# A change to a kernel

A Trainium2 kernel in raw Bass. Each change is traced through the code before it is run; then its result is given, and at the end why.

## The inputs

From the reference program:

~~~python
D_MODEL = 1024
BATCH = 1
SEQ = 512
DEPTH = 2
HG_HEADS = 4
HG_DK = 128
HG_DV = 128
HG_WIDTH = HG_HEADS * HG_DK
HG_CHUNK = 64
AT_HEADS = 8
AT_KV_HEADS = 2
AT_HEAD_DIM = 64
AT_WIDTH = AT_HEADS * AT_HEAD_DIM
AT_KV_WIDTH = AT_KV_HEADS * AT_HEAD_DIM
WINDOW = 128
ATT_BLOCK = 128
N_BRANCH = 2
D_FF = 2816
N_NORMS = 6
EPS = 1e-6
IN_SIZES = (HG_WIDTH, HG_WIDTH, HG_WIDTH, HG_WIDTH,
            AT_WIDTH, AT_KV_WIDTH, AT_KV_WIDTH, D_MODEL, D_MODEL)
D_IN = sum(IN_SIZES)
IN_SPLITS = tuple(int(v) for v in np.cumsum(IN_SIZES)[:-1])
D_BRANCH = 512
D_MIX = 3 * D_BRANCH
A_HEADS = 4
A_QK_DIM = 64
A_V_DIM = 2 * A_QK_DIM
A_QK_COLS = A_HEADS * 2 * A_QK_DIM
A_V_COLS = A_HEADS * A_V_DIM
B_HEADS = 4
B_QK_DIM = 64
B_V_DIM = 128
B_QK_COLS = B_HEADS * B_QK_DIM
B_V_COLS = B_HEADS * B_V_DIM
RET_CHUNK = 128
ROPE_BASE = 10000.0
C_GROUPS = 4
C_GROUP_DIM = D_BRANCH // C_GROUPS
POOL_WINDOWS = (2, 4, 8, 16)
NUM_BUCKETS = 32
MAX_DISTANCE = 128
Q_BLOCK = 128
def setup_inputs(seed=0):
    out = dict(first_inputs(seed))
    for name, value in second_inputs(seed + 1).items():
        if name != "x":
            out[name + "_2"] = value
    return out
def setup_inputs(seed=0):
    import zlib
    import numpy as np
    out = dict(_drawn_inputs(seed))
    spreads = {}
    factors = {'attn_sinks': 2.673, 'diff_subln_w_2': 5.914, 'pool_scale_2': 2.741, 'rel_bias_2': 5.241}
    for name, (base, spread) in spreads.items():
        noise = np.random.default_rng([zlib.crc32(name.encode()), seed]).standard_normal(out[name].shape)
        drawn = base * np.exp(spread * noise) if base else spread * noise
        out[name] = __import__('jax').numpy.asarray(drawn.astype(out[name].dtype))
    for name, factor in factors.items():
        out[name] = (out[name] * factor).astype(out[name].dtype)
    return out
~~~

## The kernel

This version passes the check below. Parts that the changes do not touch are left out, as marked.

~~~python
from contextlib import ExitStack, contextmanager
import numpy as np
import concourse.bass as bass
from concourse import mybir
F32 = mybir.dt.float32
F16 = mybir.dt.float16
I8 = mybir.dt.int8
ALU = mybir.AluOpType
ACT = mybir.ActivationFunctionType
AX = mybir.AxisListType
P = 128
T = 512
D = 1024
KD = D // P
DEPTH = 2
FF = 2816
KF = FF // P
EPS = 1e-6
NB = T // P
HG_HEADS = 4
LEVELS = (64, 32, 16, 8, 4, 2, 1)
AT_HEADS = 8
WSCALE = 1024.0
ASCALE = 64.0
DS = 1.0 / (WSCALE * ASCALE)
N_CONST = 16 * 2
SLOT = 2048
C_GN2, C_GN4, C_GNEXT, C_HG, C_SINK, C_LB, C_OMLB, NP1 = 0, 8, 16, 24, 25, 33, 37, 41
K_DIST, K_COS, K_SIN, K_REL, K_EDGE, NK = 0, 256, 768, 1280, 2176, 2240
C_NEXT2, C_SUBLN, C_PSCALE, C_LAMI, C_OMLAMI, C_DECAY, C_DL, NP2 = 0, 8, 9, 13, 14, 15, 23, 279
A_HEADS = B_HEADS = 4
# ... lines 32 to 38 stand in the diff
HT = T // 2
# ... lines 40 to 48 stand in the diff
MIX2_COL = dict(aq=0, ak=512, av=1024, ag=1536, bq=2048, bk=2304, bv=2560, bg=3072, cu=3584, cg=4096)
MIX2_UNITS = len(MIX2_ORDER)
MIX2_SLOTS = consecutive((0, 0, 0, 1) + (2,) * 14)
RET_SLOT, POOL_SLOT = 19, 28
POOL_ORDER = (0, 2, 3, 1)
RET_ORDER = ((0, 1, 2, 3), (0, 2, 3, 1))
DOWN = (3, 3, 4, 4, 4, 4)
DOWN_FIRST = (0, 3, 6, 10, 14, 18)
# ... lines 57 to 70 stand in the diff
            lev_pre=32, lev_exp=32, lev_done=32, off_done=4, o_done=4, o_ss=4, o_rt=4, o_rc=4, o_rb=4, sc_done=8, mx_ready=8, ex_done=8, pt_done=8,
            at_done=8, at_hi=8, s_clear=1, g_ready=2, lev_ready=32, lev_taken=32, off_taken=4, o_sq=4, o_ready=4, at_ready=8, p_ready=8, pt_ready=8, m_ready=8)
PER2 = dict(split=24, land0=32 * 12, land1=32 * 12, hi_split=24, unit_done=23, evac=MIX2_DVE, evac_a=MIX2_ACT, pre_act=2, act_done=2, y_park=4, y_done=4,
            dec_pre=4, dec_done=4, sc_done=16, mx_ready=16, ex_done=16, p_ready=16, pt_done=16,
            pt_ready=16, o_rc=8, o_done=8, o_sq=8, o_ss=8, o_rt=8, o_rb=8, o_cp=8, m_ready=12, rot_ready=2, rot_land=64, dup_land=32, ret_done=16, ret_ready=16, pw_land=16,
            pool_sum=1, pool_in=4, pool_done=4, pool_free=1, x_ready=4, rx=4, xn_ready=4, tp_done=8, hh_ready=8, h_ready=8)
SET_UP = dict(pre_act=PER1["pre_act"] + 1, act_done=PER1["act_done"] + 1)
LAST2 = dict(hi_split=21, land0=32 * 10, land1=32 * 11, gp_land=16)
class Tally:
    def __init__(self, **start):
        self.base, self.n, self.l, self.per, self.j, self.jper = dict(start), {}, 0, {}, 0, {}
    def next(self, name, by=1):
        self.n[name] = self.n.get(name, 0) + by
        return self.now(name)
    def now(self, name):
        v = self.base.get(name, 0) + self.n.get(name, 0)
        if self.per.get(name):
            v = self.l * self.per[name] + v
        if self.jper.get(name):
            v = self.j * self.jper[name] + v
        return v
    def at(self, name, count):
        return self.now(name) - self.n.get(name, 0) + count
# ... lines 94 to 105 left out
    def steps(self, reg, count, per):
        start = dict(self.n)
# ... lines 108 to 113 left out
def attn_steps(quarter):
    return [(step, at.index(quarter)) for step, at in sorted(enumerate(ATTN_STEPS), reverse=True) if quarter in at]
def build_program(nc, a, out):
    with ExitStack() as ctx:
# ... lines 118 to 144 left out
        arena = sb("arena", [P, 26048])
# ... lines 146 to 164 left out
        hq, hk, hG, hV, hgs = f32(0, 4, T), f32(8, 4, T), f32(16, 4, T), f32(24, NB, T), f32(32, 4, T)
        aq, ak, av = f32(40, 4, T), f32(48, T), f32(50.5, NB, P)
# ... lines 167 to 199 left out
        land = [sem("land0"), sem("land1")]
        hi_split = sem("hi_split")
        split = sem("split")
        unit_done = sem("unit_done")
        evac = sem("evac")
        evac_a = sem("evac_a")
        pre_act = sem("pre_act")
        act_done = sem("act_done")
        a_ready = sem("a_ready")
# ... lines 209 to 281 left out
        def _(sp):
# ... lines 283 to 294 left out
            def slot_free():
                sp.wait_ge(split, t.next("split"))
            def post_gain(src):
                sp.dma_start(gp[:], src).then_inc(gp_land, 16)
            def down_slot(s, src, first, n, cols):
                slot_free()
                half(s, 0, src[:, first:first + 2, cols], 2, HD)
                half(s, 2 * HD, src[:, first + 2:first + n, cols], n - 2, HD)
            def ffn(l, which):
                with sp.Fori(0, KF // 2) as j, t.steps(j, KF // 2, dict(split=2)):
                    for s in range(2):
                        col = bass.ds(j * 256 + s * P, P)
                        slot_free()
                        half(s, 1024, wg[which][l, :, :, col], KD, P)
                        half(s, 0, wu[which][l, :, :, col], KD, P)
                for i in range(12):
                    cols = slice((i // 6) * HD, (i // 6 + 1) * HD)
                    down_slot(i % 2, wd[which][l], DOWN_FIRST[i % 6], DOWN[i % 6], cols)
                    if i == 1:
                        post_gain(a["post_gains"][l, 2 * which])
            for b in range(2):
                sp.dma_start(x[:, b], x_in[:, b]).then_inc(x_land[b], 16)
            for l in range(DEPTH):
                with t.layers(0, PER1, 1):
# ... lines 319 to 325 stand in the diff
                    for n in range(4):
                        slot_free()
                        for e, w in enumerate((w_bh, w_ba)):
                            half(n % 2, e * 1024, w[l, :, :, n * 256:(n + 1) * 256], 4, 256)
                    for n in range(4):
                        down_slot(n % 2, w_out[l], 4 * (n % 2), 4, slice((n // 2) * HD, (n // 2 + 1) * HD))
                        if n == 1:
                            post_gain(a["post_gains"][l, 1])
                    ffn(l, 1)
            for l in range(DEPTH):
                with t.layers(0, PER2, 1):
                    for n, (kind, part) in enumerate(MIX2_ORDER):
                        first = MIX2_COL[kind] + part * 256
                        slot_free()
                        for e in range(2):
                            half(n % 2, e * 1024, w_in2[l, :, 4 * e:4 * e + 4, first:first + 256], 4, 256)
                        if l == 0 and n == 3:
                            sp.wait_ge(spread, 16 * A_HEADS)
                            sp.wait_ge(tp_done, 8 + 24 * DEPTH)
                            for hd in range(A_HEADS):
                                sp.dma_start(toep[:, hd], bass.AP(rel_copies.tensor, hd * P * 2 * T + P - 1, [[2 * T - 1, P], [1, TW]])).then_inc(toep_land, 16)
# ... lines 347 to 357 left out
        def _(pe):
            t = Tally(split=2)
# ... lines 360 to 365 left out
            def unit_ready(banks=True):
                pe.wait_ge(split, t.next("split"))
                if banks:
                    pe.wait_ge(evac, t.next("evac"))
# ... lines 370 to 381 left out
            def turned(banks, src, hf, g):
                if g >= 2:
                    pe.wait_ge(h_ready, t.now("h_ready") + 4 * hf + g - 1)
                for c in (2 * g, 2 * g + 1):
                    for i in range(2):
                        at = (c % 2) * HT + i * P
                        last = nc.tensor.transpose(banks[2 * hf + g % 2][:, at:at + P], src[:, 2 * hf + i, c * P:(c + 1) * P], ident[:])
                last.then_inc(tp_done, 1)
            def first_units(banks, at, old, src, by_unit=False):
                def part(i, g, hf):
                    hcol = slice(hf * HT, (hf + 1) * HT)
# ... lines 393 to 399 left out
                t.next("evac", 2)
                pe.wait_ge(split, t.next("split"))
                if by_unit:
                    for g in range(4):
                        pe.wait_ge(h_ready, base + g + 1)
                        part(0, g, 0)
                for g in range(4):
                    if not by_unit:
                        pe.wait_ge(h_ready, base + g + 1)
                        part(0, g, 0)
                    if g == 0:
                        pe.wait_ge(split, t.next("split"))
                    part(1, g, 0)
# ... lines 413 to 417 left out
                for g in range(4):
                    pe.wait_ge(h_ready, base + 5 + g)
                    last = part(0, g, 1)
                    if g == 0:
                        turned(old, src, 1, 3)
                last.then_inc(unit_done, 1)
                for g in range(4):
                    last = part(1, g, 1)
                last.then_inc(unit_done, 1)
# ... lines 427 to 439 left out
            def tail(banks, src, ks, acc, first, last_layer=False):
# ... lines 441 to 448 left out
                token_part(banks[3], 3, 0, ks[0], acc, first, False).then_inc(unit_done, 1)
# ... lines 450 to 457 left out
            def fast_unit(s, banks):
# ... lines 459 to 461 left out
                def part(ps, weight, moving, first):
# ... lines 463 to 478 left out
                pe.wait_ge(split, t.next("split"))
                pe.wait_ge(evac, t.next("evac"))
                part(alpha, gate_low, low(tok0), True).then_inc(prod, 1)
                part(beta, gate_high, high(tok0), True)
                pe.wait_ge(split_s, t.next("split_s"))
                pe.wait_ge(copied, t.next("copied"))
                part(alpha, s2, mixed(1), False).then_inc(prod, 1)
                part(gamma, s1, mixed(0), True).then_inc(prod, 1)
                pe.wait_ge(copied, t.next("copied"))
                part(alpha, s3, mixed(2), False).then_inc(prod, 1)
                pe.wait_ge(copied, t.next("copied"))
                part(gamma, s4, high(tok1), False)
                pe.wait_ge(copied, t.next("copied"))
                part(alpha, up_high, mixed(3), False).then_inc(unit_done, 1)
            def ffn(banks, old, by_unit=False):
                first_units(banks, up_at, old, xn, by_unit)
                for s in range(2):
                    pe.wait_ge(split, t.next("split"))
                    t.next("evac")
# ... lines 498 to 501 left out
                    last.then_inc(unit_done, 1)
                with pe.Fori(0, FAST // 2) as j, t.steps(j, FAST // 2, dict(split=2, evac=2, split_s=2, copied=8)):
# ... lines 504 to 509 left out
                for i in range(10):
                    unit_ready(banks=False)
                    if i < 6:
                        pe.wait_ge(a_ready, t.now("a_ready") + DOWN_FIRST[i] + DOWN[i])
                    if i in (0, 6):
                        pe.wait_ge(evac, t.now("evac") + (2 if i else 1))
# ... lines 516 to 518 left out
                    last.then_inc(unit_done, 1)
                tail(old, xn, (slot_ks(4), slot_ks(5)), acc, False)
                t.next("a_ready", KF)
# ... lines 522 to 531 left out
            def diag_scores(hd):
                pe.wait_ge(lev_taken, t.next("lev_taken"))
                for b in range(NB):
                    c = slice(b * P, (b + 1) * P)
                    last = nc.tensor.matmul(pm[1][:, c], hk[:, hd, c], hq[:, hd, c], start=True, stop=True)
# ... lines 537 to 561 left out
            def attn_scores(h):
# ... lines 563 to 566 left out
                elif h == 1:
# ... lines 568 to 571 left out
                for c in range(4):
                    r = slice(64 * (c % 2), 64 * (c % 2) + 64)
                    keys = ak if c % 2 == kv else ak_other
                    last = nc.tensor.matmul(pm[2 * kv + c % 2][:, (c // 2) * 256:(c // 2) * 256 + w],
                                            aq[r, 2 * kv + c // 2, n * P:(n + 1) * P], keys[r, (n + 1) * P - w:(n + 1) * P], start=True, stop=True)
# ... lines 577 to 585 left out
            def attn_out(h):
# ... lines 587 to 589 left out
                for c in range(4):
                    r = slice((c % 2) * 64, (c % 2) * 64 + 64)
                    for kb in range(nk):
                        last = nc.tensor.matmul(pm[2 * kv][r, (c // 2) * P:(c // 2 + 1) * P],
                                                av[:, n + 1 - nk + kb, kv * 64:kv * 64 + 64], PT[:, 4 * kv + c, kb * P:(kb + 1) * P],
                                                start=kb == 0, stop=kb == nk - 1)
                last.then_inc(at_done, 1)
            def mixer_slot(q):
                hd, step = divmod(q, 5)
                if step == 0 and 1 <= hd <= HG_HEADS:
                    head_out(hd - 1)
                if step == 1 and 1 <= hd <= HG_HEADS:
                    head_norm()
                if step == 2 and 1 <= hd <= HG_HEADS:
                    head_scale(pm[3])
                if hd < HG_HEADS:
                    if step < 4:
                        level_scores(2 * step)
                    if step < 3:
                        level_scores(2 * step + 1)
                    if step == 3:
                        diag_scores(hd)
                    if step == 4:
                        off_scores(hd)
# ... lines 614 to 624 left out
            def token_unit(s, width, blocks=range(NB)):
                for b in blocks:
                    c = slice(b * P, (b + 1) * P)
                    ps = pu[2 * s + b // 2][:, (b % 2) * 256:(b % 2) * 256 + width]
                    for k in range(KD):
                        at = (k // 4) * 4 * width + (k % 4) * width
                        w1, w2 = w_hi[:, s, at:at + width], w_lo[:, s, at:at + width]
                        last = product(ps, h_hi[:, k, c], h_lo[:, k, c], w1, w2, k == 0, k == KD - 1)
                return last
            def mixer():
                first_v, first_a = t.now("evac") + 2, t.now("evac_a")
                def mix_banks_free(n):
                    by_act, by_dve = evacuated(n - 1, True), evacuated(n - 1, False)
                    if by_act:
                        pe.wait_ge(evac_a, first_a + by_act)
                    if by_dve:
                        pe.wait_ge(evac, first_v + by_dve)
                t.next("evac", MIX_DVE - 2)
                t.next("evac_a", MIX_ACT)
                first_units(set_a, in_at, set_b, xn)
                for n, (kind, _) in list(enumerate(MIX_ORDER))[2:]:
                    s = n % 2
# ... lines 647 to 655 stand in the diff
                            last = col_half(s, i // 2, 256, range(4 * (i % 2), 4 * (i % 2) + 4))
                            if i == 3:
                                last.then_inc(unit_done, 1)
                            if i % 2 and slots:
                                mixer_slot(slots.pop(0))
                            attn(4 * (n - ATTN_UNIT) + i - 1)
                    else:
                        col_half(s, 0, 256)
                        if len(slots) > 1:
                            mixer_slot(slots.pop(0))
                        col_half(s, 1, 256).then_inc(unit_done, 1)
                    for q in slots:
                        mixer_slot(q)
                t.next("o_ready", HG_HEADS)
                branch = (([v[:] for v in ohg_hi], [v[:] for v in ohg_lo], pu),
                          ([oat_hi[:, c] for c in range(4)], [oat_lo[:, c] for c in range(4)], pm))
                def branch_part(n, br, e):
                    s = n % 2
                    r_hi, r_lo, banks = branch[br]
                    for k in range(4):
                        at = br * 1024 + k * 256 + e * P
                        last = product(banks[2 * s + e][:], *weights(s, at), r_hi[k], r_lo[k], k == 0, k == 3)
                    return last
                for quarter, (n, e) in enumerate(((0, 0), (0, 1), (1, 0), (1, 1)), 4 * (MIX_UNITS - ATTN_UNIT) - 1):
                    if e == 0:
                        unit_ready()
                        pe.wait_ge(evac_a, first_a + MIX_ACT - 1 + n)
# ... lines 683 to 686 left out
                for n in range(4):
# ... lines 688 to 692 left out
                    branch_part(n, 1, 1).then_inc(unit_done, 1)
# ... lines 694 to 696 left out
                for i in range(2):
                    unit_ready(banks=False)
                    if i == 0:
                        pe.wait_ge(evac, t.now("evac") + 1)
# ... lines 701 to 704 left out
                    last.then_inc(unit_done, 1)
                pe.wait_ge(evac, t.now("evac") + 2)
# ... lines 707 to 750 left out
            def mixer2_slot(q):
# ... lines 752 to 778 left out
                if 0 <= hd < B_HEADS and step == 1:
                    pe.wait_ge(ret_ready, t.next("ret_ready", NB))
                    if hd % 2 == 0:
                        pe.wait_ge(evac, t.at("evac", 2 + evacuated(MIX2_ORDER.index(("bv", hd // 2)) + 1, False, MIX2_ORDER)))
# ... lines 783 to 794 left out
            def unit_part(kind, s, i):
                if kind in ("av", "bv"):
                    return token_unit(s, 256, (i,))
                return col_half(s, i // 2, 256, range(4 * (i % 2), 4 * (i % 2) + 4))
            def mixer2(l):
                t.next("evac", MIX2_DVE - 2)
                t.next("evac_a", MIX2_ACT)
                first_units((set_a, pu)[l], in_at, (set_b, pm)[l], (xn, xn2)[l])
                begun = []
                for n, (kind, _) in list(enumerate(MIX2_ORDER))[2:]:
                    s = n % 2
                    slots = list(MIX2_SLOTS[n])
                    unit_ready(banks=False)
                    by_act = evacuated(n - 1, True, MIX2_ORDER)
                    if by_act:
                        pe.wait_ge(evac_a, t.at("evac_a", by_act))
                    pe.wait_ge(evac, t.at("evac", 2 + evacuated(n - 1, False, MIX2_ORDER)))
                    starts = slots[0:1] if len(slots) > 1 else [], slots[-1:]
                    for e in range(2):
# ... lines 814 to 818 left out
                        if e:
                            last.then_inc(unit_done, 1)
# ... lines 821 to 828 left out
                for i in range(4):
                    unit_ready(banks=False)
                    if i == 0:
                        pe.wait_ge(evac, t.now("evac") + 2)
                        for unit in range(2):
                            pe.wait_ge(evac_a, t.now("evac_a") - 1 + unit)
# ... lines 835 to 844 left out
                    last.then_inc(unit_done, 1)
# ... lines 846 to 864 left out
            for l in range(DEPTH):
                with t.layers(0, PER1, 1):
# ... lines 867 to 873 left out
        def _(v):
            t = Tally()
            V = nc.vector
            v.sem_inc(split, 2)
            v.sem_inc(evac, 2)
# ... lines 879 to 886 left out
            def set_up():
# ... lines 888 to 894 left out
                V.tensor_tensor(small[:, 8:12], b1, small[:, 0:4], ALU.subtract).then_inc(pre_act, 1)
                v.wait_ge(act_done, t.next("act_done"))
# ... lines 897 to 905 left out
            def lo(s, n=SLOT):
                t.next(f"land{s}", 32)
                v.wait_ge(hi_split, t.next("hi_split"))
                V.scalar_tensor_tensor(out=w_lo[:, s, 0:n], in0=stage[:, s, 0:n], scalar=WSCALE, in1=w_hi[:, s, 0:n],
                                       op0=ALU.mult, op1=ALU.subtract).then_inc(split, 1)
            def lo_first(i):
                t.next(f"land{i}", 32)
                v.wait_ge(hi_split, t.next("hi_split"))
                V.scalar_tensor_tensor(out=first_w[i][1], in0=stage[:, i], scalar=WSCALE, in1=first_w[i][0],
                                       op0=ALU.mult, op1=ALU.subtract).then_inc(split, 1)
# ... lines 916 to 941 left out
            def split_h(banks, hf, g, gain):
                v.wait_ge(hh_ready, t.next("hh_ready"))
                for c in (2 * g, 2 * g + 1):
                    last = V.scalar_tensor_tensor(out=h_lo[:, c, hf * HT:(hf + 1) * HT], in0=banks[2 * hf + g % 2][:, (c % 2) * HT:(c % 2 + 1) * HT],
                                                  scalar=gain[:, c:c + 1], in1=h_hi[:, c, hf * HT:(hf + 1) * HT], op0=ALU.mult, op1=ALU.subtract)
# ... lines 947 to 965 left out
            def normed(dst, bank, scale=1.0):
                return V.tensor_scalar(dst, bank, DS * scale, None, ALU.mult)
            def plain_evac(banks, f, s):
                t.next("unit_done")
                v.wait_ge(act_done, t.next("act_done"))
                V.scalar_tensor_tensor(out=tb[:, s], in0=banks[2 * s + 1][:], scalar=DS * ASCALE, in1=tc[:, s], op0=ALU.mult, op1=ALU.mult).then_inc(evac, 1)
# ... lines 972 to 974 left out
                V.tensor_tensor(a_lo[:, f], tb[:, s].unsqueeze(1), a_hi[:, f], ALU.subtract).then_inc(a_ready, 1)
# ... lines 976 to 1011 left out
            def low_direct(s):
                v.wait_ge(hi_split, t.next("hi_split"))
                V.scalar_tensor_tensor(out=w_lo[:, s, 512:], in0=stage[:, s, 512:], scalar=WSCALE, in1=w_hi[:, s, 512:],
                                       op0=ALU.mult, op1=ALU.subtract).then_inc(split, 1)
# ... lines 1016 to 1022 left out
            def gate_second(s, banks):
                v.wait_ge(unit_done, t.next("unit_done"))
                V.tensor_tensor(ta[:, s, HT:], sc[:, 4 * s + 1], banks[2][:, 0:HT], ALU.add).then_inc(pre_act, 1)
# ... lines 1026 to 1031 left out
            def gated(s, banks):
                v.wait_ge(act_done, t.next("act_done"))
                V.scalar_tensor_tensor(out=tb[:, s, 0:HT], in0=banks[0][:, 0:HT], scalar=DS * ASCALE, in1=tc[:, s, 0:HT], op0=ALU.mult, op1=ALU.mult)
                V.scalar_tensor_tensor(out=tb[:, s, HT:], in0=sc[:, 4 * s + 2], scalar=DS * ASCALE, in1=tc[:, s, HT:],
                                       op0=ALU.mult, op1=ALU.mult).then_inc(evac, 1)
            def gated_low(s, f):
                v.wait_ge(ah_ready, t.next("ah_ready"))
                V.tensor_tensor(a_lo[:, f], tb[:, s].unsqueeze(1), a_hi[:, f], ALU.subtract).then_inc(a_ready, 1)
# ... lines 1040 to 1044 left out
            def ffn(banks, old, gain, layer=None):
# ... lines 1046 to 1069 left out
                with v.Fori(0, FAST // 2 - 1) as j, t.steps(j, FAST // 2 - 1, dict(unit_done=2, land0=32, land1=32, act_done=2, hi_split=2, copied=8,
# ... lines 1071 to 1084 left out
                for i in range(10):
                    t.next("unit_done")
# ... lines 1087 to 1089 left out
                t.next("unit_done")
# ... lines 1091 to 1096 left out
            def decayed(p):
# ... lines 1098 to 1100 left out
                q, k = hq[:, hd], hk[:, hd]
# ... lines 1102 to 1117 left out
                        return w.rearrange("p (n u l) -> p n u l", u=2, l=LEVELS[i])[:, :, 1]
                    n = P // (2 * LEVELS[i])
                    V.copy_predicated(S[:, :, 0:P].rearrange("p b (n u l) -> p b n u l", u=2, l=LEVELS[i])[:, :, :, 1],
                                      late(mask[:, i]).unsqueeze(1).to_broadcast([P, NB, n, LEVELS[i]]),
                                      pm[i % 2][:, 0:T // 2].rearrange("p (b n l) -> p b n l", b=NB, l=LEVELS[i])).then_inc(lev_taken, 1)
                else:
                    V.copy_predicated(S[:, :, 0:P], mask[:, i].unsqueeze(1).to_broadcast([P, NB, P]),
                                      pm[i % 2][:].rearrange("p (b c) -> p b c", b=NB)).then_inc(lev_taken, 1)
            def levels(*ps):
                for p in ps:
                    if p + 2 < 8 * HG_HEADS:
                        decayed(p + 2)
                v.drain()
                for p in ps:
                    hd, i = divmod(p, 8)
                    if i == 0 and hd:
                        v.wait_ge(o_done, t.next("o_done"))
                    if i < len(LEVELS):
                        merge(i)
            def invert_head():
                v.wait_ge(o_rt, t.next("o_rt"))
                V.reciprocal(r_col[:, NB:], r_col[:, NB:]).then_inc(o_rc, 1)
            def head_post(hd):
                v.wait_ge(o_rb, t.next("o_rb"))
                V.scalar_tensor_tensor(out=tc[:, 0], in0=sq[:, 1], scalar=lp[:, C_HG:C_HG + 1], in1=pm[3][:], op0=ALU.mult, op1=ALU.mult)
                v.drain()
                V.tensor_tensor(tc[:, 0], tc[:, 0], hgs[:, hd], ALU.mult)
                v.drain()
                V.tensor_copy(ohg_hi[hd], tc[:, 0])
                v.drain()
                V.tensor_tensor(ohg_lo[hd], tc[:, 0], ohg_hi[hd], ALU.subtract).then_inc(o_ready, 1)
            def attn_softmax(h):
                n, kv = divmod(h, 2)
                w = P if n == 0 else 2 * P
                mine, mx, neg, sink = (slice(at + 4 * kv, at + 4 * kv + 4) for at in (0, 0, 8, 16))
                v.wait_ge(sc_done, t.next("sc_done"))
                for c in range(4):
                    ps = pm[2 * kv + c % 2][:, (c // 2) * 256:(c // 2) * 256 + w]
                    V.scalar_tensor_tensor(out=L[:, 4 * kv + c, 0:w], in0=cst[:, K_DIST + 2 * P - w:K_DIST + 2 * P],
                                           scalar=-2.0 ** -(4 * kv + c + 1.0), in1=ps, op0=ALU.mult, op1=ALU.add)
                v.drain()
                V.reduce_max(small[:, mx], L[:, mine, 0:w], AX.X)
                v.drain()
                sinks = lp[:, C_SINK + 4 * kv:C_SINK + 4 * kv + 4]
                V.tensor_tensor(small[:, mx], small[:, mx], sinks, ALU.max)
                v.drain()
# ... lines 1164 to 1184 left out
            def mixer_slot(q, unit_work=None):
                hd, step = divmod(q, 5)
                if hd < HG_HEADS:
                    if step < 3:
                        levels(hd * 8 + 2 * step, hd * 8 + 2 * step + 1)
                    elif step == 3:
                        levels(hd * 8 + 6)
                        merge(7)
                    else:
                        levels(hd * 8 + 7)
                    if unit_work:
                        unit_work()
                if step == 1 and 1 <= hd <= HG_HEADS:
                    invert_head()
                if step == 2 and 1 <= hd <= HG_HEADS:
                    head_post(hd - 1)
                if unit_work and hd >= HG_HEADS:
                    unit_work()
# ... lines 1203 to 1208 left out
            def mixer():
                first_a = t.now("evac_a")
                lo(1)
                def unit_work(n):
                    kind, part = MIX_ORDER[n]
                    s = n % 2
                    banks = set_a[2 * s:2 * s + 2] if n < 2 else pu[2 * s:2 * s + 2]
                    if n == 2:
                        v.drain()
                    if n and evacuated(n, True) > evacuated(n - 1, True):
                        v.wait_ge(evac_a, first_a + evacuated(n, True))
                    if n == 2:
                        first_levels()
                    if kind in ACT_KINDS:
                        t.next("unit_done")
                    else:
                        v.wait_ge(unit_done, t.next("unit_done"))
                    if kind in ("hi", "av"):
                        w = P if kind == "av" else 256
                        for b in range(NB):
                            dst = av[:, b] if kind == "av" else hV[:, b, part * 256:(part + 1) * 256]
                            last = normed(dst, banks[b // 2][:, (b % 2) * 256:(b % 2) * 256 + w])
                        last.then_inc(evac, 1)
# ... lines 1232 to 1238 stand in the diff
                        v.wait_ge(evac_a, first_a + evacuated(n + 1, True))
                        for e in range(2):
                            c = 2 * part + e
                            V.tensor_scalar(ta[:, e], tb[:, e], lp[:, C_OMLB + c:C_OMLB + c + 1], lp[:, C_LB + c:C_LB + c + 1], ALU.mult, ALU.add)
                            V.tensor_scalar(hk[:, c], tc[:, e], lp[:, C_OMLB + c:C_OMLB + c + 1], None, ALU.mult)
                        v.drain()
                        V.tensor_scalar(ta[:], ta[:], 2.0 ** -64, None, ALU.max).then_inc(pre_act, 1)
                        v.wait_ge(act_done, t.next("act_done"))
                        for e in range(2):
                            for b in range(NB):
                                last = V.tensor_tensor_scan(hG[:, 2 * part + e, b * P:(b + 1) * P], ones[:], tb[:, e, b * P:(b + 1) * P], 0.0, ALU.mult, ALU.add)
                        last.then_inc(g_ready, 1)
                for n in range(ATTN_UNIT):
                    slots = list(MIX_SLOTS[n])
                    for q in slots[:-1]:
                        mixer_slot(q)
                    if slots:
                        mixer_slot(slots[-1], lambda: unit_work(n))
                    else:
                        unit_work(n)
                first_slot, second_slot = MIX_SLOTS[ATTN_UNIT]
                mixer_slot(first_slot)
                attn_softmax(0)
                attn_probs(0)
                mixer_slot(second_slot)
                attn_softmax(1)
                attn_low(0)
                unit_work(ATTN_UNIT)
# ... lines 1267 to 1269 left out
                unit_work(ATTN_UNIT + 1)
# ... lines 1271 to 1274 left out
                unit_work(ATTN_UNIT + 2)
# ... lines 1276 to 1280 left out
                unit_work(ATTN_UNIT + 3)
# ... lines 1282 to 1284 left out
                unit_work(ATTN_UNIT + 4)
# ... lines 1286 to 1288 left out
                unit_work(ATTN_UNIT + 5)
# ... lines 1290 to 1292 left out
                t.next("evac_a", MIX_ACT)
                v.wait_ge(evac_a, first_a + MIX_ACT)
                for n in range(4):
                    s = n % 2
                    v.wait_ge(unit_done, t.next("unit_done"))
# ... lines 1298 to 1301 left out
                    last.then_inc(evac, 1)
# ... lines 1303 to 1315 left out
                for n in range(2):
                    t.next("unit_done")
                    lo(n)
                park(set_a, 1.0)
                t.next("unit_done")
                turn(set_b, xn, post, lp[:, C_GN4:C_GN4 + KD])
            pending = []
            def settle():
                if pending:
                    v.wait_ge(evac_a, t.at("evac_a", pending.pop()))
            def layer_scalars():
# ... lines 1327 to 1332 left out
                V.reduce_sum(small[:, 8:10], prod, AX.X).then_inc(pre_act, 1)
                v.wait_ge(act_done, t.next("act_done"))
# ... lines 1335 to 1337 left out
                V.tensor_scalar(small[:, 24:32], small[:, 16:24], 1.0, None, ALU.subtract).then_inc(pre_act, 1)
# ... lines 1339 to 1346 left out
                v.wait_ge(act_done, t.next("act_done"))
# ... lines 1348 to 1402 left out
            def mixer2_slot(q, between):
# ... lines 1404 to 1433 left out
                if 0 < hd <= B_HEADS and step == 1:
                    v.wait_ge(evac_a, t.at("evac_a", evacuated(MIX2_ORDER.index(("bg", (hd - 1) // 2)) + 1, True, MIX2_ORDER)))
# ... lines 1436 to 1443 left out
            def pool_post():
                for gr in POOL_ORDER:
                    v.drain()
                    v.wait_ge(evac_a, t.at("evac_a", evacuated(MIX2_ORDER.index(("cg", gr // 2)) + 1, True, MIX2_ORDER)))
# ... lines 1448 to 1451 left out
            def evacuate2(l, n):
                kind, part = MIX2_ORDER[n]
# ... lines 1454 to 1456 left out
                if kind in ACT_KINDS:
                    t.next("unit_done")
                    pending.append(evacuated(n + 1, True, MIX2_ORDER))
                else:
                    v.wait_ge(unit_done, t.next("unit_done"))
                if kind in ("av", "bv"):
                    dst, first = dV if kind == "av" else bV, part * 256
                    for b in range(NB):
                        last = normed(dst[:, b, first:first + 256], banks[b // 2][:, (b % 2) * 256:(b % 2) * 256 + 256])
                    last.then_inc(evac, 1)
                elif kind in ("aq", "bk"):
                    for e in range(2):
                        dst = bk[:, e] if kind == "bk" else daq[:, 2 * part + e]
                        last = normed(dst, banks[e][:], 0.125)
                    last.then_inc(evac, 1)
                    if kind == "bk":
                        v.drain().then_inc(rot_ready, 1)
                elif kind not in ACT_KINDS:
                    for e in range(2):
                        if kind == "ak":
                            dst = dak[:, 2 * part + e]
                        elif kind == "bq":
                            dst = bq[:, e]
                        else:
                            dst = cu[:, 2 * part + e, PAD:PAD + T]
                        last = normed(dst, banks[e][:])
                    last.then_inc(evac, 1)
            def mixer2(l):
# ... lines 1485 to 1488 left out
                for n in range(2, MIX2_UNITS):
                    slots = list(MIX2_SLOTS[n])
# ... lines 1491 to 1495 left out
                    if len(slots) > 1:
                        mixer2_slot(slots.pop(0), low)
                    else:
                        low()
                    if slots:
                        mixer2_slot(slots[0], evacuate)
# ... lines 1502 to 1506 left out
                t.next("evac_a", MIX2_ACT)
                for i in range(4):
                    v.wait_ge(unit_done, t.next("unit_done"))
# ... lines 1510 to 1513 left out
                t.next("unit_done")
# ... lines 1515 to 1546 left out
            for l in range(DEPTH):
                with t.layers(0, dict(PER1, **({} if l else SET_UP)), 1):
# ... lines 1549 to 1552 left out
            for l in range(DEPTH):
                with t.layers(0, dict(PER2, **LAST2) if l else PER2, 1):
# ... lines 1555 to 1559 left out
        def _(s_):
            t = Tally(evac=2)
            A = nc.scalar
            def hi(s, n=SLOT):
                s_.wait_ge(land[s], t.next(f"land{s}", 32))
                s_.wait_ge(unit_done, t.next("unit_done"))
                A.activation(w_hi[:, s, 0:n], stage[:, s, 0:n], ACT.Copy, scale=WSCALE).then_inc(hi_split, 1)
            def hi_after_tail():
                s_.wait_ge(land[1], t.next("land1", 32))
                A.activation(w_hi[:, 1], stage[:, 1], ACT.Copy, scale=WSCALE).then_inc(hi_split, 1)
            def hi_first(i):
                s_.wait_ge(land[i], t.next(f"land{i}", 32))
                A.activation(first_w[i][0], stage[:, i], ACT.Copy, scale=WSCALE).then_inc(hi_split, 1)
            def act(out_, in_, func, scale=1.0):
                s_.wait_ge(pre_act, t.next("pre_act"))
                A.activation(out_, in_, func, scale=scale).then_inc(act_done, 1)
# ... lines 1576 to 1596 left out
            def split_h(banks, hf, g, gain):
                s_.wait_ge(tp_done, t.next("tp_done"))
                for c in (2 * g, 2 * g + 1):
                    last = A.activation(h_hi[:, c, hf * HT:(hf + 1) * HT], banks[2 * hf + g % 2][:, (c % 2) * HT:(c % 2 + 1) * HT],
                                        ACT.Copy, scale=gain[:, c:c + 1])
                last.then_inc(hh_ready, 1)
            def turn(banks, gain, q=None):
# ... lines 1604 to 1620 left out
                hi(0)
                for g in range(4):
                    split_h(banks, 1, g, gain)
            def ffn(banks, old, gain, set_up=False):
                def gate_act(of, s):
                    s_.wait_ge(unit_done, t.next("unit_done"))
                    A.activation(tc[:, s], of[2 * s][:], ACT.Silu, scale=DS).then_inc(act_done, 1)
# ... lines 1628 to 1640 left out
                def silu(s):
                    s_.wait_ge(pre_act, t.next("pre_act"))
                    A.activation(tc[:, s], ta[:, s], ACT.Silu, scale=DS).then_inc(act_done, 1)
                def gated_high(s, f):
                    s_.wait_ge(evac, t.next("evac"))
                    A.activation(a_hi[:, f], tb[:, s].unsqueeze(1), ACT.Copy).then_inc(ah_ready, 1)
                def step(s, f, plain=False):
                    alpha, beta, gamma = sets[s]
                    s_.wait_ge(land[1 - s], t.next(f"land{1 - s}", 32))
                    if plain:
                        s_.wait_ge(evac, t.next("evac"))
                        gate_act(old, 1 - s)
                        direct(1 - s, 512, 1280)
                    else:
                        s_.wait_ge(unit_done, t.next("unit_done"))
# ... lines 1656 to 1658 left out
                    direct(1 - s, 1280, 2048).then_inc(hi_split, 1)
# ... lines 1660 to 1672 left out
                s_.wait_ge(evac, t.next("evac"))
                gate_act(old, 0)
                s_.wait_ge(land[0], t.next("land0", 32))
                direct(0, 512, 2048).then_inc(hi_split, 1)
                high_sums(0, 0, 4)
                step(0, None, plain=True)
                t.next("evac", PLAIN - 2)
                with s_.Fori(0, FAST // 2 - 1) as j, t.steps(j, FAST // 2 - 1, dict(unit_done=2, land0=32, land1=32, pre_act=2, prod=8, s_ready=2, evac=2)):
                    step(1, bass.ds(j * 2 + PLAIN, 1))
                    step(0, bass.ds(j * 2 + PLAIN + 1, 1))
                for s in range(2):
                    hi(s, DOWN[s] * HD)
# ... lines 1685 to 1694 left out
                for i in range(10):
                    hi(i % 2, DOWN[(i + 2) % 6] * HD)
# ... lines 1697 to 1715 left out
            def mixer_slot(q):
                hd, step = divmod(q, 5)
                if step == 0 and 1 <= hd <= HG_HEADS:
                    s_.wait_ge(o_done, t.next("o_done"))
                    A.activation(sq[:, 0], pm[2][:], ACT.Square)
                    A.activation(sq[:, 1], pm[2][:], ACT.Copy).then_inc(o_sq, 1)
                if hd < HG_HEADS:
                    for p in ((hd * 8 + 2 * step, hd * 8 + 2 * step + 1) if step < 3 else (hd * 8 + step + 3,)):
                        if step == 4:
                            s_.wait_ge(off_done, t.next("off_done"))
                            A.activation(S[:, 0, P:], pm[2][:, 0:3 * P], ACT.Copy)
                            A.activation(S[:, 1, P:3 * P], pm[3][:, 0:2 * P], ACT.Copy)
                            A.activation(S[:, 2, P:2 * P], pm[3][:, 2 * P:3 * P], ACT.Copy).then_inc(off_taken, 1)
                        if p + AHEAD < 8 * HG_HEADS:
                            decays(p + AHEAD)
                if step == 1 and 1 <= hd <= HG_HEADS:
                    s_.wait_ge(o_ss, t.next("o_ss"))
                    root(r_col[:, NB:], pm[3][:, 0:NB], 1.0 / P).then_inc(o_rt, 1)
# ... lines 1734 to 1753 left out
            def gate(n):
                part = MIX_ORDER[n][1]
                for e in range(2):
                    last = A.activation(gates[:, 2 * part + e], pu[2 * (n % 2) + e][:], ACT.Tanh, scale=0.5 * DS)
                last.then_inc(evac_a, 1)
            def mixer():
                first_v = t.now("evac")
                t.next("evac", MIX_DVE + 4)
                hi_after_tail()
                for n, (kind, part) in enumerate(MIX_ORDER[:ATTN_UNIT]):
# ... lines 1764 to 1767 left out
                    for q in MIX_SLOTS[n][:-1]:
                        mixer_slot(q)
                    if n < 2:
                        s_.wait_ge(unit_done, t.next("unit_done"))
                    else:
                        hi(n % 2)
                    for q in MIX_SLOTS[n][-1:]:
                        mixer_slot(q)
                    if kind == "ak":
                        s_.wait_ge(evac, first_v + evacuated(n + 1, False))
                        for g in range(2):
                            A.dma_start(ak_other[64 * g:64 * g + 64], ak[64 * (g ^ 1):64 * (g ^ 1) + 64]).then_inc(ak_land, 16)
                    if kind == "hf":
# ... lines 1781 to 1783 left out
                        last.then_inc(evac_a, 1)
                        act(tb[:], ta[:], ACT.Ln)
                    elif kind in ("hq", "hg"):
                        for e in range(2):
                            last = A.activation(dict(hq=hq, hg=hgs)[kind][:, 2 * part + e], banks[e][:], ACT.Silu, scale=DS)
                        last.then_inc(evac_a, 1)
                    elif kind == "gate":
                        gate(n)
                for q in MIX_SLOTS[ATTN_UNIT]:
                    mixer_slot(q)
                attn_exp(0)
                hi(0)
                gate(ATTN_UNIT)
# ... lines 1797 to 1800 left out
                hi(1)
                attn_high(1)
                attn_exp(2)
                gate(ATTN_UNIT + 1)
# ... lines 1805 to 1807 left out
                hi(0)
                gate(ATTN_UNIT + 2)
# ... lines 1810 to 1812 left out
                hi(1)
                gate(ATTN_UNIT + 3)
# ... lines 1815 to 1818 left out
                hi(0)
                attn_high(5)
                attn_exp(6)
                gate(ATTN_UNIT + 4)
                attn_taken(6)
                attn_exp(7)
                hi(1)
                attn_high(6)
                gate(ATTN_UNIT + 5)
                attn_taken(7)
                attn_high(7)
                for n in range(4):
                    hi(n % 2)
                root(zero[:, 1:2], ones[:, 0:1], 1.0)
                for n in range(2):
                    hi(n)
# ... lines 1835 to 1876 left out
            def mixer2(l):
                hi_after_tail()
                for n, (kind, part) in enumerate(MIX2_ORDER):
                    if n < 2:
                        t.next("unit_done")
                    else:
                        hi(n % 2)
                    if kind in ACT_KINDS:
                        for e in range(2):
                            last = A.activation(dict(ag=dgs, bg=bgs, cg=cgs)[kind][:, 2 * part + e], pu[2 * (n % 2) + e][:], ACT.Silu, scale=DS)
                        last.then_inc(evac_a, 1)
# ... lines 1888 to 1896 left out
                for i in range(4):
                    hi(i % 2)
                if l < DEPTH - 1:
                    turn(pm, lp2[:, C_NEXT2:C_NEXT2 + KD])
                else:
                    t.next("unit_done")
# ... lines 1903 to 1925 left out
            s_.wait_ge(land[0], t.next("land0", 32))
            A.activation(w_hi[:, 0], stage[:, 0], ACT.Copy, scale=WSCALE).then_inc(hi_split, 1)
            for sem_, dst, src in ((consts, pk1[:], "pk1"), (consts, pk2[:], "pk2"), (cst_land, mask[:], "mask"), (cst_land, cst[:], "cst")):
                A.dma_start(dst, a[src]).then_inc(sem_, 16)
            for l in range(DEPTH):
                with t.layers(0, dict(PER1, **({} if l else SET_UP)), 1):
# ... lines 1932 to 1934 left out
            for l in range(DEPTH):
                with t.layers(0, dict(PER2, **LAST2) if l else PER2, 1):
                    mixer2(l)
        @block.gpsimd
        def _(g):
# ... lines 1940 to 1999 left out
            for l in range(DEPTH):
                with t.layers(0, PER1, 1):
                    h_forms(NB, l == 0)
                    g.wait_ge(unit_done, t.at("unit_done", U_FFN + 1))
                    clear_mixer()
                    recurrence()
                    t.next("unit_done", 2 * U_FFN + U_MIX)
# ... lines 2007 to 2015 left out
            for l in range(DEPTH):
                with t.layers(0, dict(pool_free=1), 1):
# ... lines 2018 to 2084 left out
~~~

## The check

Each version is built for the chip and then run in the instruction-level simulator with its race detector on. The run must end, and the outputs must be finite and agree with the reference within bounds. A version can fail by a data race, a semaphore race, a deadlock, NaN or inf, wrong values, a read of memory that it has not written, or a refusal by the build. The simulator fills memory that was never written with NaN and refuses most reads of bytes that still belong to an earlier tile.

## Change 1, to the kernel above

~~~diff
--- before.py
+++ after.py
@@ -32,7 +32,7 @@
 POOL_WINDOWS = (2, 4, 8, 16)
 PAD = 8
 TW = T + 3 * P
-MIX_ORDER = [("hf", 0), ("hq", 0), ("hf", 1), ("hi", 0), ("hq", 1), ("aq", 0), ("hg", 0), ("aq", 1), ("hi", 1), ("aq", 2), ("hg", 1), ("aq", 3),
+MIX_ORDER = [("hf", 0), ("hq", 0), ("hf", 1), ("hi", 0), ("hq", 1), ("aq", 0), ("hg", 0), ("hi", 1), ("aq", 1), ("hg", 1),
              ("gate", 0), ("ak", 0), ("gate", 1), ("av", 0)] + [("gate", n) for n in range(2, 8)]
 MIX_COL = dict(hq=0, hf=512, hi=1024, hg=1536, aq=2048, ak=2560, av=2688, gate=2816)
 MIX_UNITS = len(MIX_ORDER)
@@ -40,9 +40,9 @@
 HD = D // 2
 def consecutive(counts):
     return [tuple(range(sum(counts[:i]), sum(counts[:i + 1]))) for i in range(len(counts))]
-MIX_SLOTS = consecutive((0, 0, 0, 1, 2, 1, 2, 1, 2, 1, 2, 1, 2, 2, 2, 2, 2, 0, 0, 0, 0, 0))
+MIX_SLOTS = consecutive((0, 0, 0, 1) + (2,) * 11 + (0,) * 5)
 AHEAD = 4
-ATTN_UNIT = 16
+ATTN_UNIT = 14
 ATTN_STEPS = ((0, 3, 5, 8, 11, 14, 17, 20), (3, 6, 9, 12, 15, 18, 21, 24), (4, 7, 10, 13, 16, 19, 22, 25))
 MIX2_ORDER = [("aq", 0), ("ak", 0), ("av", 0), ("aq", 1), ("ak", 1), ("ag", 0), ("av", 1), ("ag", 1), ("cu", 0), ("cu", 1),
               ("bq", 0), ("bk", 0), ("bv", 0), ("bg", 0), ("bv", 1), ("bg", 1), ("cg", 0), ("cg", 1)]
@@ -57,14 +57,14 @@
 OUT2_LATE = (8, 10, 11, 9)
 PLAIN = 4
 FAST = KF - PLAIN
-FFN_SLOTS, MIX_ALL = 22 + 12, 22 + 4 + 4
+FFN_SLOTS, MIX_ALL = 22 + 12, MIX_UNITS + 4 + 4
 U_FFN, U_MIX = FFN_SLOTS - 1, MIX_ALL - 1
 ACT_KINDS = ("hf", "hq", "hg", "gate", "ag", "bg", "cg")
 def evacuated(n, by_act, order=MIX_ORDER):
     return sum((kind in ACT_KINDS) == by_act for kind, _ in order[:n])
 MIX_ACT, MIX_DVE = evacuated(MIX_UNITS, True), evacuated(MIX_UNITS, False)
 MIX2_ACT, MIX2_DVE = evacuated(MIX2_UNITS, True, MIX2_ORDER), evacuated(MIX2_UNITS, False, MIX2_ORDER)
-PER1 = dict(split=98, land0=32 * 49, land1=32 * 49, hi_split=98, unit_done=95, evac=44 + MIX_DVE + 4, evac_a=MIX_ACT, a_ready=44, pre_act=2 + 2 * FAST, act_done=46,
+PER1 = dict(split=96, land0=32 * 48, land1=32 * 48, hi_split=96, unit_done=93, evac=44 + MIX_DVE + 4, evac_a=MIX_ACT, a_ready=44, pre_act=2 + 2 * FAST, act_done=46,
             prod=8 * FAST, copied=8 * FAST, s_ready=2 * FAST, s_split=2 * FAST, split_s=2 * FAST, ah_ready=2 * FAST, tf_ready=8, tf_hi=8, forms_ready=2, wh_ready=6,
             y0_sq=12, y_park=12, y_done=12, y_sq=12, rt=12, ak_land=32, x_ready=12, rx=12, xn_ready=12, tp_done=24, hh_ready=24, h_ready=24,
             bias_ready=3, gp_land=48,
@@ -319,7 +319,7 @@
                     ffn(l, 0)
                     for i, (kind, part) in enumerate(MIX_ORDER):
                         slot_free()
-                        n = P if kind in ("aq", "ak", "av") else 256
+                        n = P if kind in ("ak", "av") else 256
                         first = MIX_COL[kind] + part * n
                         for e in (1, 0):
                             half(i % 2, e * 4 * n, w_in[l, :, 4 * e:4 * e + 4, first:first + n], 4, n)
@@ -647,9 +647,14 @@
                     slots = list(MIX_SLOTS[n])
                     unit_ready(banks=False)
                     mix_banks_free(n)
-                    if kind in ("hi", "av"):
-                        token_unit(s, 256 if kind == "hi" else P).then_inc(unit_done, 1)
-                    elif kind in ("ak", "aq"):
+                    if kind == "hi":
+                        token_unit(s, 256, range(2))
+                        if len(slots) > 1:
+                            mixer_slot(slots.pop(0))
+                        token_unit(s, 256, range(2, NB)).then_inc(unit_done, 1)
+                    elif kind == "av":
+                        token_unit(s, P).then_inc(unit_done, 1)
+                    elif kind == "ak":
                         col_half(s, 0, P).then_inc(unit_done, 1)
                     elif n >= ATTN_UNIT:
                         for i in range(4):
@@ -1232,7 +1237,9 @@
                     elif kind == "ak":
                         normed(ak, banks[0][:]).then_inc(evac, 1)
                     elif kind == "aq":
-                        normed(aq[:, part], banks[0][:], 0.125).then_inc(evac, 1)
+                        for e in range(2):
+                            last = normed(aq[:, 2 * part + e], banks[e][:], 0.125)
+                        last.then_inc(evac, 1)
                     if n >= 2:
                         lo(s)
                     if kind == "hf":
~~~

### Trace

1. Hunks in order.
 - `MIX_ORDER`: four 128-wide `aq` units become two 256-wide ones; 22 units become 20. Now 0 hf0, 1 hq0, 2 hf1, 3 hi0, 4 hq1, 5 aq0, 6 hg0, 7 hi1, 8 aq1, 9 hg1, 10 gate0, 11 ak, 12 gate1, 13 av, 14–19 gates 2–7.
 - `MIX_SLOTS`, `ATTN_UNIT`: recurrence slots per unit; attention starts at unit 14.
 - `MIX_ALL`: now computed from `MIX_UNITS`.
 - `PER1`: `split`, `land0`, `land1`, `hi_split`, `unit_done`.
 - SP: `aq` weights are loaded 256 wide into `stage`.
 - PE: `hi` is split around a slot; `aq` falls to the general `else`, banks `pu[2s]` and `pu[2s+1]`.
 - DVE: `aq` writes two blocks of `aq` from two banks.

2. Counts. `MIX_ALL` = 20+4+4 = 28, formerly 30. Slots per layer: 34+28+34 = 96, so `split=96`, `hi_split=96` and 48 loads per parity at 32 each. `unit_done` = 33+27+33 = 93. Two units fewer keeps slot parity. `evac` uses `MIX_DVE`, which falls from 8 to 6 by formula (hi 2, aq 2, ak, av); `MIX_ACT` stays 14. The counts close.

3. Slots. The counts `(0,0,0,1)+(2,)*11+(0,)*5` have 20 entries and sum to 23, as before (1+2+1+2+1+2+1+2+1+2+2+2+2+2 = 23). Unit 3 holds slot 0; unit 4: 1,2; unit 5: 3,4; unit 6: 5,6; unit 7: 7,8; unit 8: 9,10; unit 9: 11,12; unit 10: 13,14; unit 13: 19,20; unit 14: 21,22. `first_slot, second_slot = MIX_SLOTS[ATTN_UNIT]` unpacks 21 and 22. `4 * (MIX_UNITS - ATTN_UNIT) - 1` is 23 both times. Formerly unit 8 held 7,8 and unit 7 held only 6, so head work now runs earlier relative to the units.

4. The `aq` shapes. `first = 2048 + part*256`, parts 0 and 1, covers 2048–2559, ending at `ak=2560`. Each half is 4 by 256 at `e*1024`, filling 2048 columns. PE runs `col_half(s, 0, 256)`, a slot, then `col_half(s, 1, 256).then_inc(unit_done, 1)`. DVE writes `aq[:, 2*part+e]` from `banks[e]`, so blocks 0–3 are all written, fp32 from PSUM with one tensor input, which is legal. One `evac` follows the second of the two writes, and DVE is strict FIFO. Closed.

5. The `hi` split. Blocks 0,1 lie in bank `pu[2s]`, blocks 2,3 in `pu[2s+1]`. Could the slot between them break an accumulation group? `level_scores` and the head work use `pm`, and each block's K loop ends inside `token_unit`. For unit 3, `len(slots)` is 1, so slot 0 runs afterwards. For unit 7, slot 7 runs in the middle, then `unit_done`, then slot 8. DVE does slot 7, the levels of slot 8, and then waits for `unit_done`, which PE increments before its slot 8. No cycle arises.

6. Are head inputs ready at their earlier slots? Head 2 begins at slot 10, p = 16. `decays(16)` is issued at p = 12 (slot 7, unit 7) and `decayed(16)` at p = 14 (slot 8, unit 7). hf1 is unit 2 and hq1 is unit 4. DVE's `unit_work(5)` waits `evac_a` for unit 4, since `evacuated(5, True)` is 4 and `evacuated(4, True)` is 3. That comes before unit 7, so `hq` closes for DVE. `hV` part 1 (unit 7) is first needed by `head_out(2)` at slot 15, unit 11; its wait lies in left-out lines, but the margin is four units.

7. The output gate `hgs`. ACT writes it at unit 6: `A.activation(dict(hq=hq, hg=hgs)[kind][:, 2 * part + e], ... ACT.Silu` then `last.then_inc(evac_a, 1)`. DVE reads it in `head_post(hd - 1)`: `V.tensor_tensor(tc[:, 0], tc[:, 0], hgs[:, hd], ALU.mult)`. For head 0 this is slot 7 = (1, 2), now the first slot of unit 7. What orders the read after the write?

8. DVE's wait for unit 6 is in `unit_work(7)`: `evacuated(7, True)` = 5 exceeds `evacuated(6, True)` = 4, so it waits `first_a + 5`. But the DVE loop runs `for q in slots[:-1]: mixer_slot(q)` first: slot 7 with `head_post(0)`, and only inside slot 8 `unit_work(7)`. The wait comes after the read. With the old table slot 7 was in unit 8, after `unit_work(7)`, so the wait preceded it.

9. Does another wait cover it? ACT's order at unit 6 is slot 5, `hi(0)`, slot 6 (decays for p = 14, 15, then `root(...).then_inc(o_rt, 1)`), then the two Silu writes. DVE at unit 6 waits `hi_split` in `lo(0)` and `o_rt` in `invert_head`; both are incremented before the Silu. `unit_work(6)` itself only counts `t.next("unit_done")` and has no `evac_a` wait, because unit 5 is `aq`.

10. DVE at slot 7: `levels(12, 13)` calls `decayed(14)` and `decayed(15)`, whose exponentials belong to ACT's slot 6, again before the Silu. The exponentials of ACT's slot 7 are p = 16, 17, first needed in DVE's slot 8. `merge(4)` and `merge(5)` follow PE's scores, built from operands already prepared. `head_post` waits only `o_rb`.

11. `o_rb` announces the broadcast in `pm[3]`, which PE must write in `head_scale(pm[3])` at slot 7; its body is left out, but its input is the reciprocal that DVE signalled with `o_rc`. Did PE observe the Silu before it? At unit 7 `mix_banks_free(7)` waits `first_a + evacuated(6, True)` = 4, units up to 5, so not hg0. The weights of unit 7 were split by ACT's `hi(1)` at unit 5. PE therefore brings no such order either.

12. Thus ACT's write of `hgs[:, 0]` and DVE's read of it have no printed edge. The Trainium skill's overview says engines run in parallel and synchronize only through semaphores, so the likely time lead of ACT is no order.

13. The second half: hg1 is unit 9, waited in `unit_work(10)`. `head_post(2)` is at slot 17, unit 12. Closed. `head_post(1)` at slot 12 reads `hgs[:, 1]` in unit 9, after `unit_work(7)`. Closed. Attention from unit 14 finds `aq` evacuated at units 5 and 8, ahead of `ak` at 11.

14. Weighing: counts, widths, banks and slot totals agree. The one fault is the read in `head_post(0)`, moved ahead of the `evac_a` wait for hg0. It is unordered in each of the first two layers. If timing is kind the values are right, yet a race detector should report the pair on SBUF `hgs`. The residual doubt is a hidden edge in the left-out helper lines. The forecast is a data race.

Verdict before the run: it fails with a data race (chance of passing: 13 in 100).

### Result

The version failed with a data race.

~~~text
RaceCondition: Single-core race (core 0)
READ(arena) without proper synchronization with prior op WRITE(arena) which is Activation instruction #346, but this READ is only synchronized with Activation instructions through #345.
Prior Instruction I-17594 : ACT Activation out=[dt.float32@arena_set+8192:[[26048, 128], [1, 512]]] in=[dt.float32@pu0_set:[[512, 128], [1, 512]], 0, 0.0000152587890625, 0] func=ActivationFunctionType.Silu 
Current Instruction I-13684 : DVE TensorTensor out=[dt.float32@tc_set:[[1024, 128], [1, 512]]] in=[dt.float32@tc_set:[[1024, 128], [1, 512]], dt.float32@arena_set+8192:[[26048, 128], [1, 512]]] op=AluOpType.mult 
~~~

## Trying a fix

Steps 7 to 12 found this: DVE I-13684 is `head_post(0)` reading `hgs[:, 0]` at `arena_set+8192`; I-17594 is the Silu of unit 6, Activation #346, while DVE is ordered only through #345. `head_post` must itself wait for its own `hg` unit, whatever the slot table.

~~~diff
--- before.py
+++ after.py
@@ -1145,4 +1145,5 @@
             def head_post(hd):
                 v.wait_ge(o_rb, t.next("o_rb"))
+                v.wait_ge(evac_a, t.now("evac_a") + evacuated(MIX_ORDER.index(("hg", hd // 2)) + 1, True))
                 V.scalar_tensor_tensor(out=tc[:, 0], in0=sq[:, 1], scalar=lp[:, C_HG:C_HG + 1], in1=pm[3][:], op0=ALU.mult, op1=ALU.mult)
                 v.drain()
~~~

The wait asks for 5 evacuations for heads 0 and 1 and 6 for heads 2 and 3; `evac_a` is advanced in DVE's tally only after all four heads. No cycle arises: `invert_head` in slot 6 already needs ACT's `o_rt`, and the Silu follows that without another wait. No count changes. The remaining risk is a second unordered pair in left-out lines, from units or slots moved earlier. Chance of passing: 86 in 100.

The patched version passed the check.

The run confirms the cause and the single wait; the patched version was not run on a chip. The patch cures the fault. `head_post(0)` now also waits for the Silu into `hgs[:, 1]`, which it does not read, because one `evac_a` increment follows both writes; later heads were already ordered. "`head_post` must itself wait" is too strong: a wait in DVE's unit loop, ahead of slot 7, would order the read as well.

## Why change 1 failed

The deciding rule is in the Trainium skill's overview: engines synchronize only through semaphores, and unsynced access to the same memory is a real hazard. Before the change, `unit_work(7)` ran in slot 6 and so placed its wait ahead of `head_post(0)`; `head_post` itself held no wait on `evac_a`, only the one on `o_rb`. A chip may therefore multiply by a stale gate; whether its timing would do so is not run.

The trace in hindsight. The forecast was right. Steps 7 and 8 decided it, and steps 9 to 11 shut the other routes; the message agrees, since DVE is ordered only through the instruction just before the Silu.

Recounted, these hold: 96 slots, 93 `unit_done`, 23 recurrence slots, `evacuated(7, True)` of 5 and `evacuated(6, True)` of 4.

Step 11 rested on the left-out body of `head_scale`, and step 6 on left-out lines for `head_out(2)`. The result settles the first doubt, as no hidden edge covered the read; the patched version, with only the one wait added, settles the second for the simulator.

To carry over. When a change of unit order or slot table moves a consumer to an earlier slot, check that the wait which used to precede it still does, especially where that wait lives inside another unit's work rather than beside the read.
